# A change to a kernel

A Trainium2 kernel in Tile. Each change is traced through the code before it is run; then its result is given, and at the end why.

## The inputs

From the reference program:

~~~python
D_MODEL = 1024
BATCH = 1
SEQ = 512
DEPTH = 2
DEC_BATCH = 8
DEC_SEQ = 1
PAST_LEN = 2048
PAGE_SIZE = 128
N_A_LAYERS = DEPTH // 2
N_B_LAYERS = DEPTH - N_A_LAYERS
POOL_WINDOWS = (2, 4, 8, 16)
N_POOL_GROUPS = len(POOL_WINDOWS)
POOL_GROUP = D_MODEL // N_POOL_GROUPS
POOL_BUF = max(POOL_WINDOWS) - 1
HEAD_DIM = 64
N_HEADS = D_MODEL // HEAD_DIM
N_KV_HEADS = 4
GROUP = N_HEADS // N_KV_HEADS
KV_DIM = N_KV_HEADS * HEAD_DIM
WINDOW = 128
BLOCK = WINDOW
ROT_DIM = HEAD_DIM // 4
ROPE_THETA = 500000.0
D_FF = 2816
EPS = 1e-5
kernel_name = 'yoco_pool_swa_sink_macaron_step'
_drawn_inputs = setup_inputs
def setup_inputs(seed: int = 0) -> dict:
    key = jax.random.key(seed)
    ks = jax.random.split(key, 20)
    f32 = jnp.float32
    wb = min(WINDOW, PAST_LEN)
    nrm = lambda k, s, sc: jax.random.normal(k, s, f32) * sc
    return {
        'x_prompt': nrm(ks[0], (BATCH, SEQ, D_MODEL), 1.0),
        'x_sample': nrm(ks[1], (DEC_BATCH, DEC_SEQ, D_MODEL), 1.0),
        'state_pool': nrm(ks[2], (N_A_LAYERS, DEC_BATCH, POOL_BUF, D_MODEL), 1.0),
        'cache_k_win': nrm(ks[3], (DEC_BATCH, wb, N_KV_HEADS, HEAD_DIM), 1.0),
        'cache_v_win': nrm(ks[4], (DEC_BATCH, wb, N_KV_HEADS, HEAD_DIM), 1.0),
        'norm_g': 1.0 + nrm(ks[5], (DEPTH, 3, D_MODEL), 0.05),
        'ffn_w_gate': nrm(ks[6], (DEPTH, 2, D_MODEL, D_FF), D_MODEL ** -0.5),
        'ffn_w_up': nrm(ks[7], (DEPTH, 2, D_MODEL, D_FF), D_MODEL ** -0.5),
        'ffn_w_down': nrm(ks[8], (DEPTH, 2, D_FF, D_MODEL), D_FF ** -0.5),
        'pool_w': nrm(ks[9], (N_A_LAYERS, N_POOL_GROUPS, POOL_GROUP, POOL_GROUP), POOL_GROUP ** -0.5),
        'pool_scale': 1.0 + nrm(ks[10], (N_A_LAYERS, D_MODEL), 0.1),
        'kv_norm_g': 1.0 + nrm(ks[11], (D_MODEL,), 0.05),
        'w_kv': nrm(ks[12], (D_MODEL, 2 * KV_DIM), D_MODEL ** -0.5),
        'w_q': nrm(ks[13], (N_B_LAYERS, D_MODEL, N_HEADS * HEAD_DIM), D_MODEL ** -0.5),
        'w_o': nrm(ks[14], (N_B_LAYERS, N_HEADS * HEAD_DIM, D_MODEL), (N_HEADS * HEAD_DIM) ** -0.5),
        'attn_sinks': nrm(ks[15], (N_B_LAYERS, N_HEADS), 0.5),
        'final_norm_g': 1.0 + nrm(ks[16], (D_MODEL,), 0.05),
    }
def setup_inputs(seed=0):
    import zlib
    import numpy as np
    out = dict(_drawn_inputs(seed))
    spreads = {}
    factors = {'attn_sinks': 8.0}
    for name, (base, spread) in spreads.items():
        noise = np.random.default_rng([zlib.crc32(name.encode()), seed]).standard_normal(out[name].shape)
        drawn = base * np.exp(spread * noise) if base else spread * noise
        out[name] = __import__('jax').numpy.asarray(drawn.astype(out[name].dtype))
    for name, factor in factors.items():
        out[name] = (out[name] * factor).astype(out[name].dtype)
    return out
~~~

## The kernel

This version passes the check below. Parts that the changes do not touch are left out, as marked.

~~~python
import math
from contextlib import ExitStack
import numpy as np
import concourse.bass as bass
import concourse.tile as tile
from concourse import mybir
from concourse.masks import make_identity
from concourse._compat import with_exitstack
F32 = mybir.dt.float32
F32R = mybir.dt.float32r
I32 = mybir.dt.int32
AF = mybir.ActivationFunctionType
ALU = mybir.AluOpType
AX = mybir.AxisListType
P = 128
D = 1024
KT = 8
FF = 2816
SP = 512
NS = 8
TOK = SP + NS
TW = TOK + NS
H = TOK // 2
PARTS = (8, 8, 6)
LAG = 2
NPL = (3, 2, 2, 2)
HD = 64
NB = SP // P
WINS = (2, 4, 8, 16)
EPS = 1e-5
PAST = 2048
NEG = -1.0e30
C_MASK = 0
C_COS = C_MASK + 512
C_SIN = C_COS + TOK
C_SEL = C_SIN + TOK
C_AB = C_SEL + 32
C_END = C_AB + 2
B_G = 0
B_S = 512
B_T = 520
B_W = 776
# ... lines 43 to 78 left out
def rows(raw):
    return raw.rearrange("p k c -> p (k c)").rearrange("p (r k c) -> p r k c", r=2, k=KT)
class Weights:
    def __init__(self, nc, rawp, splp, chunks_ahead, ahead):
        self.nc, self.rawp, self.splp = nc, rawp, splp
        self.ca, self.ahead = chunks_ahead, ahead
        self.chunks, self.items = [], []
        self.nl = self.na = self.ns = self.ng = 0
        self.late = None
    def chunk(self, *dmas):
        self.chunks.append([list(dmas), None, None])
        return len(self.chunks) - 1
    def piece(self, ch, view):
        self.items.append([ch, view, None])
    def last(self):
        if self.late is not None:
            self.piece(*self.late)
            self.late = None
    def load(self, i):
        while self.nl <= min(i, len(self.chunks) - 1):
            self.begin(len(self.chunks[self.nl][0]))
            self.nl += 1
    def begin(self, n):
        c = self.chunks[self.nl]
        if c[1] is None:
            c[1] = self.rawp.tile([P, KT, 256], F32, tag="raw", name=f"raw{self.nl}")
        for f in c[0][:n]:
            f(c[1])
        c[0] = c[0][n:]
    def add_up(self, i):
        while self.na <= min(i, len(self.chunks) - 1):
            c = self.chunks[self.na]
            if c[2]:
                c[2](c[1])
            self.na += 1
    def sums(self, ch, again):
        G, V, tmp = self.nc.gpsimd, self.nc.vector, {}
        def blk(raw, r, c):
            return rows(raw)[:, r - 1, 4 * c - 4 : 4 * c, :]
        def loaded(raw):
            s1 = self.splp.tile([P, 4, P], F32, tag="S", name="S", bufs=4)
            tmp[1] = s1
            again(s1)
            G.dma_start(s1, blk(raw, 2, 2), accum_op=ALU.add)
            G.dma_start(blk(raw, 2, 1), blk(raw, 1, 1), accum_op=ALU.add)
        self.chunks[ch][2] = loaded
        def s2(raw):
            V.tensor_tensor(blk(raw, 1, 1), blk(raw, 1, 1), tmp[1], op=ALU.add)
            return blk(raw, 1, 1)
        def s4(raw):
            V.tensor_tensor(blk(raw, 1, 2), blk(raw, 1, 2), blk(raw, 1, 1), op=ALU.add)
            return blk(raw, 1, 2)
        self.piece(ch, lambda raw: blk(raw, 1, 1))
        self.piece(ch, lambda raw: tmp[1])
        self.last()
        self.piece(ch, s2)
        self.piece(ch, lambda raw: blk(raw, 1, 2))
        self.piece(ch, s4)
        self.piece(ch, lambda raw: blk(raw, 2, 1))
        self.late = (ch, lambda raw: blk(raw, 2, 2))
    def _split(self, i):
        nc = self.nc
        while self.ns <= min(i, len(self.items) - 1):
# ... lines 142 to 146 left out
            wh = self.splp.tile([P, 4, P], F32R, tag="wh", name="wh")
            wl = self.splp.tile([P, 4, P], F32R, tag="wl", name="wl")
# ... lines 149 to 159 left out
    def get(self):
        self._split(self.ng)
        w = self.items[self.ng][2]
        self.ng += 1
        return w
    def prefetch(self):
        self._split(self.ng - 1 + self.ahead)
@with_exitstack
def yoco_step(ctx, tc, ins, outs):
# ... lines 169 to 172 left out
    V, S, T = nc.vector, nc.scalar, nc.tensor
    cp = ctx.enter_context(tc.tile_pool(name="cp", bufs=1))
    big = ctx.enter_context(tc.tile_pool(name="big", bufs=8))
    rawp = ctx.enter_context(tc.tile_pool(name="rawp", bufs=3))
    splp = ctx.enter_context(tc.tile_pool(name="splp", bufs=6))
    psp = ctx.enter_context(tc.tile_pool(name="psp", bufs=4, space=bass.MemoryType.PSUM))
    cnt = [0]
    def duo():
        cnt[0] += 1
        return psp.tile([P, 2, 512], F32, tag="ps", name=f"ps{cnt[0]}")
    def ps():
        return duo()[:, 0, :]
    def pair(tags, shape, dtype=F32R):
        return tuple(big.tile(shape, dtype, tag=t, name=t) for t in tags)
    XX, TT, HH = ("xh", "xl"), ("th", "tl"), ("hh", "hl")
    def split(dst, src, scale=None):
        hi, lo = dst
        if scale is None:
            S.activation(hi, src, AF.Copy)
            V.tensor_tensor(lo, src, hi.bitcast(F32), op=ALU.subtract)
        else:
            S.activation(hi, src, AF.Copy, scale=scale)
            V.scalar_tensor_tensor(lo, src, scale, hi.bitcast(F32), op0=ALU.mult, op1=ALU.subtract)
    def later(ins):
        return tc.keep_in_program_order(ins)
    W = Weights(nc, rawp, splp, 2, 5)
    def ld(dst, src):
        return lambda raw: later(nc.sync.dma_start(dst(raw), src))
    def plain(ch, kt, col):
        n = (kt + 1) // 2
        for k0, k1 in ((0, n), (n, kt)):
            W.piece(ch, lambda raw, k0=k0, k1=k1: raw[:, k0:k1, col : col + P])
            W.last()
# ... lines 206 to 270 left out
                ]
            )
            for m in range(4):
                W.piece(ch, lambda raw, m=m: half(raw)[:, :, m * P : (m + 1) * P])
    plan_ffn(1, 1)
    ident = cp.tile([P, P], F32, name="ident")
    make_identity(nc, ident)
    ones = cp.tile([P, P], F32, name="ones")
    V.memset(ones, 1.0)
    means = cp.tile([P, P], F32, name="means")
    V.memset(means, 1.0 / D)
    acc = cp.tile([P, TW], F32, name="acc")
    V.memset(acc[:, TOK:], 0.0)
    x = [cp.tile([P, TOK], F32, name=f"x{k}") for k in range(KT)]
    gT = cp.tile([P, 72], F32, name="gT")
    def gcol(n, k):
        return gT[:, n * 8 + k : n * 8 + k + 1]
    N_KV, N_FIN, N_PS = 6, 7, 8
    r_tok = cp.tile([P, 8], F32, name="r_tok")
    R = cp.tile([P, TOK], F32, name="R")
    def hcols(t, hf):
        return t[:, hf * H : (hf + 1) * H]
    def halves(t):
        return t.rearrange("p (h c) -> p h c", h=2)
    def square(k, pool, tag, order=lambda ins: ins):
        sq = pool.tile([P, TOK], F32, tag=tag, name="sq", bufs=1 if tag == "rp0" else 2)
        S.activation(sq, x[k], AF.Square)
        if k == 0:
            order(V.tensor_copy(acc[:, :TOK], sq))
        else:
            order(V.tensor_tensor(acc[:, :TOK], acc[:, :TOK], sq, op=ALU.add))
    nsb = [4]
    def nb(tag):
        return nsb[0] if tag == "sb" else 1 if tag.startswith("rp") else 2
    def rstd_tok():
        pss = ps()
        for t in range(5):
            lo = t * P if t < 4 else 400
            T.matmul(pss[:, t : t + 1], acc[:, lo : lo + P], ones[:, 0:1], start=True, stop=True)
        v = cp.tile([P, 5], F32, tag="nv", name="nv")
        y = cp.tile([P, 5], F32, tag="ny", name="ny")
        t1 = cp.tile([P, 5], F32, tag="nt", name="nt")
        V.tensor_scalar(v, pss[:, :5], 1.0 / D, EPS, op0=ALU.mult, op1=ALU.add)
        V.tensor_scalar(y.bitcast(I32), v.bitcast(I32), 1, None, op0=ALU.arith_shift_right)
        V.tensor_scalar(y.bitcast(I32), y.bitcast(I32), -1.0, float(0x5F3759DF), op0=ALU.mult, op1=ALU.add)
        for it in range(3):
            V.tensor_tensor(t1, y, y, op=ALU.mult)
            V.scalar_tensor_tensor(t1, t1, -0.5, v, op0=ALU.mult, op1=ALU.mult)
            o = r_tok[:, :5] if it == 2 else y
            V.scalar_tensor_tensor(o, t1, 1.5, y, op0=ALU.add, op1=ALU.mult)
    def rstd_all(pool, tags):
        v = pool.tile([P, TOK], F32, tag=tags[0], name="v", bufs=nb(tags[0]))
        y = pool.tile([P, TOK], F32, tag=tags[1], name="y", bufs=nb(tags[1]))
        pss = duo()
        for hf in range(2):
            T.matmul(pss[:, hf, :H], means, hcols(acc, hf), start=True, stop=True)
        later(V.tensor_scalar(halves(v), pss[:, :, :H], EPS, None, op0=ALU.add))
        S.activation(y, v, AF.Abs_reciprocal_sqrt)
        V.scalar_tensor_tensor(v, v, -0.5, y, op0=ALU.mult, op1=ALU.mult)
        V.tensor_tensor(v, v, y, op=ALU.mult)
        return V.scalar_tensor_tensor(R, v, 1.5, y, op0=ALU.add, op1=ALU.mult)
    def terms(w, xx):
        return ((w[0], xx[0]), (w[0], xx[1]), (w[1], xx[0]))
    def mm(w, kk, mov, banks, first, last, halves=(0, 1)):
        for i, (a, b) in enumerate(terms(w, mov)):
            for hf in halves:
                T.matmul(
                    banks[:, hf, :H],
                    a[:, kk, :],
                    hcols(b, hf),
                    start=(first and i == 0),
                    stop=(last and i == 2),
                )
    def mm_tile(mov, banks, prefetch=True):
        nk = len(mov)
        n = (nk + 1) // 2
        for k0, k1 in ((0, n), (n, nk)):
            w = W.get()
            if prefetch:
                W.prefetch()
            for k in range(k0, k1):
                mm(w, k - k0, mov[k], banks, k == 0, k == nk - 1)
    def product(mov, bank, more=False):
        w = W.get()
        W.prefetch()
        for kk in range(4):
            for i, (a, b) in enumerate(terms(w, mov[kk])):
                T.matmul(
                    bank[:, :H],
                    a[:, kk, :],
                    b,
                    start=(not more and kk == 0 and i == 0),
                    stop=(kk == 3 and i == 2),
                    skip_group_check=more,
                )
    def hidden(g, hs):
        hp = pair(hs.tags, [P, TOK])
        split(hp, g)
        hs.append(hp)
    class Hidden(list):
        def __init__(self, tags):
            self.tags = tags
    def plain_tile(tmp, mov, hs, hooks):
        pg, pu = duo(), duo()
        for k0 in (0, 4):
            for banks in (pg, pu):
                w = W.get()
                W.prefetch()
                for k in range(k0, k0 + 4):
                    mm(w, k - k0, mov[k], banks, k == 0, k == KT - 1)
                if hooks:
                    hooks.pop(0)()
        g = tmp.tile([P, TOK], F32, tag="g", name="g")
        t = tmp.tile([P, TOK], F32, tag="t", name="t")
        V.tensor_tensor(halves(g), pg[:, :, :H], halves(R), op=ALU.mult)
        S.activation(t, g, AF.Silu)
        V.scalar_tensor_tensor(halves(g), pu[:, :, :H], -1.0, halves(t), op0=ALU.mult, op1=ALU.mult)
        hidden(g, hs)
    unfinished = []
    def finish():
        if unfinished:
            unfinished.pop()()
    def strassen_tile(tmp, xx, tt, hs):
        B = lambda src, ks, hf: [tuple(hcols(z, hf) for z in src[k]) for k in ks]
        lo, up = range(4), range(4, 8)
        g = tmp.tile([P, TOK], F32, tag="g", name="g")
        t = tmp.tile([P, TOK], F32, tag="t", name="t")
        sa = tmp.tile([P, TOK], F32, tag="sa", name="sa")
        sb = tmp.tile([P, H], F32, tag="sb", name="sb", bufs=nsb[0])
        a, c = duo()[:, 0, :], duo()
        product(B(xx, lo, 0), a)
        S.copy(hcols(sa, 0), a[:, :H])
        product(B(tt, lo, 0), c[:, 1, :])
        S.copy(sb, c[:, 1, :H])
        finish()
        product(B(tt, lo, 1), a, True)
        S.copy(hcols(sa, 1), a[:, :H])
        product(B(xx, up, 0), c[:, 0, :])
        product(B(xx, up, 1), c[:, 1, :], True)
        V.tensor_tensor(halves(g), halves(sa), c[:, :, :H], op=ALU.add)
        V.tensor_tensor(g, g, R, op=ALU.mult)
        S.activation(t, g, AF.Silu)
        product(B(tt, up, 0), a, True)
        V.tensor_tensor(sb, sb, a[:, :H], op=ALU.add)
        def rest():
            V.tensor_tensor(hcols(g, 1), sb, hcols(t, 1), op=ALU.mult)
            product(B(tt, up, 1), a, True)
            V.tensor_tensor(hcols(g, 0), a[:, :H], hcols(t, 0), op=ALU.mult)
            hidden(g, hs)
        unfinished.append(rest)
    def sums(tmp, n, tt):
        for k in range(4):
            xa = tmp.tile([P, TOK], F32, tag="sa", name="xa")
            xb = tmp.tile([P, TOK], F32, tag="sa", name="xb")
            for kk, xn in ((k, xa), (k + 4, xb)):
                S.activation(xn, x[kk], AF.Copy, scale=gcol(n, kk))
            t12 = tmp.tile([P, TOK], F32, tag="sb", name="t12", bufs=nsb[0])
            t34 = tmp.tile([P, TOK], F32, tag="sb", name="t34", bufs=nsb[0])
            b11, b12, b21, b22 = hcols(xa, 0), hcols(xa, 1), hcols(xb, 0), hcols(xb, 1)
            t1, t2, t3, t4 = hcols(t12, 0), hcols(t12, 1), hcols(t34, 0), hcols(t34, 1)
            later(V.tensor_tensor(t1, b11, b12, op=ALU.subtract))
            V.scalar_tensor_tensor(t2, t1, -1.0, b22, op0=ALU.mult, op1=ALU.subtract)
            tt[k] = pair(TT, [P, TOK])
            split(tt[k], t12)
            yield
            V.tensor_tensor(t3, b22, b12, op=ALU.subtract)
            V.scalar_tensor_tensor(t4, t2, -1.0, b21, op0=ALU.mult, op1=ALU.subtract)
            tt[k + 4] = pair(TT, [P, TOK])
            split(tt[k + 4], t34)
            yield
    def ffn(fi, tmp, mov, hooks, tt, tags, after, before_last=None):
        j = 0
        for pi, n in enumerate(PARTS):
            last = pi == len(PARTS) - 1
            hs = Hidden(tags)
            for _ in range(n):
                if j < NPL[fi]:
                    plain_tile(tmp, mov, hs, hooks)
                else:
                    while hooks:
                        hooks.pop(0)()
                    strassen_tile(tmp, mov, tt, hs)
                j += 1
            nk = (n + 1) // 2
            for m0 in range(0, KT, 2):
                banks = {m: duo() for m in (m0, m0 + 1)}
                if m0 == 0:
                    late = []
                    for m in (0, 1):
                        for k0, k1 in ((0, nk), (nk, n)):
                            w = W.get()
                            for k in range(k0, min(k1, n - 1)):
                                mm(w, k - k0, hs[k], banks[m], k == 0, False)
                            finish()
                        late.append((w, m))
                    for w, m in late:
                        mm(w, n - 1 - nk, hs[n - 1], banks[m], False, True)
                    W.prefetch()
                for m in (m0, m0 + 1):
                    if m0:
                        mm_tile(hs, banks[m])
                    u = tmp.tile([P, TOK], F32, tag="sb", name="u", bufs=nsb[0])
                    V.tensor_tensor(halves(u), banks[m][:, :, :H], halves(R), op=ALU.mult)
                    V.scalar_tensor_tensor(x[m], u, -0.5, x[m], op0=ALU.mult, op1=ALU.add)
                    if last:
                        if before_last is not None:
                            next(before_last, None)
                        after(m)
    def ff_pool():
        return tc.tile_pool(name="ff", bufs=2)
    def deferred(n, tmp, tag, tags, lst, w=TOK):
        def f(k):
            z = pair(tags, [P, w])
            split(tuple(a[:, :TOK] for a in z), x[k], gcol(n, k))
            lst.append(z)
            square(k, tmp, tag)
        return f
    def start_hooks(tmp, n, tt):
        steps = sums(tmp, n, tt)
        step = lambda: next(steps, None)
        return [lambda: None, lambda: rstd_all(tmp, ("sb", "sb"))] + [step] * 8
    mov1 = []
    with ff_pool() as tmp:
        grow = tmp.tile([72, P], F32, tag="g", name="grow")
        nc.scalar.dma_start(grow[0:48, :], norm_g.rearrange("l n (k p) -> (l n k) p", p=P))
        xs = [big.tile([NS, 512], F32, tag=t, name="xs") for t in HH]
        for i in range(2):
            nc.scalar.dma_start(xs[i], x_sample[:, 0, i * 512 : (i + 1) * 512])
        nc.scalar.dma_start(grow[48:56, :], kv_norm_g.rearrange("(k p) -> k p", p=P))
        nc.scalar.dma_start(grow[56:64, :], final_norm_g.rearrange("(k p) -> k p", p=P))
        nc.scalar.dma_start(grow[64:72, :], pool_scale.rearrange("l (k p) -> (l k) p", p=P))
        sinks = cp.tile([P, 64], F32, name="sinks")
        nsinks = cp.tile([P, 64], F32, name="nsinks")
        sink_s = cp.tile([P, 2], F32, name="sink_s")
        sraw = cp.tile([P, 16], F32, name="sraw")
        xv = x_prompt[0].rearrange("(b p) c -> p b c", p=P)
        xt = {}
        for c in range(4):
            for b2 in range(2):
                xt[c, b2] = big.tile([P, 2, 256], F32, tag=TT[b2], name="xt")
                eng = nc.scalar if b2 and c < 2 else nc.sync
                later(eng.dma_start(xt[c, b2], xv[:, 2 * b2 : 2 * b2 + 2, c * 256 : (c + 1) * 256]))
            if c in (0, 2):
                W.begin(2)
        W.load(2)
        mov0, tt = [], {}
        for k in range(KT):
            if k == 0:
                pg = duo()
                T.transpose(pg[:, 0, :72], grow, ident[:72, :72])
                S.copy(gT, pg[:, 0, :72])
                px = pg[:, 1, :]
                for i in range(KT):
                    o = px[:, i * NS : (i + 1) * NS]
                    T.transpose(o, xs[i // 4][:, (i % 4) * P : (i % 4 + 1) * P], ident[:NS, :NS])
            pk = ps()
            for b in range(NB):
                src = xt[k // 2, b // 2][:, b % 2, (k % 2) * P : (k % 2 + 1) * P]
                T.transpose(pk[:, b * P : (b + 1) * P], src, ident)
            V.tensor_copy(x[k][:, SP:TOK], px[:, k * NS : (k + 1) * NS])
            if k % 2:
# ... lines 532 to 540 left out
        sel = cp.tile([P, 34], F32, name="sel")
        sts = cp.tile([P, KT, NS], F32, name="sts")
        def pool_prep():
            wp3 = pool_w[0].rearrange("g (k p) c -> p (g k) c", p=P)
            def raw(shape, src):
                r = splp.tile(shape, F32, tag="S", name="pr", bufs=4)
                nc.scalar.dma_start(r, src)
                return r
            st = [raw([120, 512], state_pool[0, :, :, i * 512 : (i + 1) * 512].rearrange("b r c -> (b r) c")) for i in (0, 1)]
            nc.scalar.dma_start(sel, consts[:, C_SEL : C_SEL + 34])
            pst = ps()
            for k in range(KT):
                T.matmul(
                    pst[:, k * NS : (k + 1) * NS],
                    st[k // 4][:, (k % 4) * P : (k % 4 + 1) * P],
                    sel[:120, (k // 2) * NS : (k // 2 + 1) * NS],
                    start=True,
                    stop=True,
                )
            V.tensor_copy(sts, pst[:, : KT * NS].rearrange("p (k s) -> p k s", k=KT))
            yield
            raws = []
            for i in range(4):
                raws.append(raw([P, 2, 256], wp3[:, 2 * i : 2 * i + 2, :]))
            for i in range(4):
                prep["w", i] = pair(TT, [P, 2, 256])
                split(prep["w", i], raws[i])
                raws.append(raw([P, 512], bands[:, i, :512]))
                yield
            for i in range(4):
                G = big.tile([P, B_T], F32R, tag="th", name="G")
                S.activation(G[:, :512], raws[4 + i], AF.Copy)
                prep["G", i] = G
                raws.append(raw([P, B_W - 512], bands[:, i, 512:]))
            yield
            for i in range(4):
                S.activation(prep["G", i][:, 512:], raws[8 + i][:, : B_T - 512], AF.Copy)
                bt = big.tile([P, 2, 256], F32R, tag="tl", name="bt")
                split((bt[:, 0, :], bt[:, 1, :]), raws[8 + i][:, B_T - 512 :])
                prep["T", i] = bt
                if i % 2:
                    yield
        ffn(0, tmp, mov0, start_hooks(tmp, 0, tt), tt, HH, deferred(1, tmp, "g", XX, mov1, TW), pool_prep())
    with tc.tile_pool(name="pm", bufs=2) as pm:
        for k in range(KT):
            split(tuple(z[:, TOK:TW] for z in mov1[k]), sts[:, k, :])
        tok0 = (0, 128, 256, 384, 400)
        r5 = pm.tile([P, 1], F32, name="r5", bufs=1)
        def zt(gi):
            pd = duo()
            banks = [pd[:, 0, :], pd[:, 1, :], ps()]
            wh, wl = prep["w", gi]
            views = []
            for tau in range(5):
                o = banks[tau // 2][:, (tau % 2) * 256 : (tau % 2) * 256 + 256]
                views.append(o)
                n = 0
                for kk in range(2):
                    xh, xl = mov1[2 * gi + kk]
                    s = slice(tok0[tau], tok0[tau] + P)
                    for a, b in ((xh, wh), (xh, wl), (xl, wh)):
                        T.matmul(o, a[:, s], b[:, kk, :], start=(n == 0), stop=(n == 5))
                        n += 1
            return views
        def zt_evac(views):
            zh = pm.tile([P, 5, 256], F32R, tag="zh", name="zh")
            zl = pm.tile([P, 5, 256], F32R, tag="zl", name="zl")
            for tau in range(5):
                split((zh[:, tau, :], zl[:, tau, :]), views[tau], r_tok[:, tau : tau + 1] if tau < 4 else r5)
            return zh, zl
        def band(gi, zz):
            zh, zl = zz
            Gt, (th, tl) = prep["G", gi], (prep["T", gi][:, 0, :], prep["T", gi][:, 1, :])
            G = lambda c: Gt[:, B_G + c : B_G + c + 256]
            for mi in range(2):
                m = 2 * gi + mi
                c = slice(mi * P, (mi + 1) * P)
                pd = duo()
                po, pso = pd[:, 0, :], pd[:, 1, :]
                pl = [(0, zh, th), (0, zl, th), (0, zh, tl), (1, zh, G(0)), (1, zl, G(0))]
                pr = [(1, zh, G(256)), (1, zl, G(256)), (2, zh, G(128)), (2, zl, G(128)), (3, zh, G(0)), (3, zl, G(0))]
                for half, lst in ((0, pl), (1, pr)):
                    for i, (tau, z, b) in enumerate(lst):
# ... lines 624 to 642 left out
        mov2 = []
        hx = pm.tile([P, KT, P], F32, name="hx", bufs=1)
        for k in range(KT):
            S.activation(hx[:, k, 0:120], x[k][:, 400:520], AF.Copy, scale=gcol(1, k))
        z0 = zt(0)
        rstd_tok()
        z1 = zt(1)
        V.tensor_scalar(r5, r_tok[:, 4:5], sel[:, 32:33], sel[:, 33:34], op0=ALU.mult, op1=ALU.add)
        e0 = zt_evac(z0)
        z2 = zt(2)
# ... lines 653 to 660 left out
        for m in range(KT):
            square(m, pm, "sq", later)
        for a in range(2):
            pt = ps()
            for k in range(4):
                T.transpose(pt[:120, k * P : (k + 1) * P], hx[:, a * 4 + k, 0:120], ident)
            hrow = splp.tile([120, 512], F32, tag="S", name="hrow", bufs=4)
            S.activation(hrow, pt[:120, :], AF.Copy, scale=r_tok[:120, 4:5])
            cols = slice(a * 512, (a + 1) * 512)
            nc.gpsimd.dma_start(pool_prompt[0, 0, :, cols], hrow[97:112, :])
            nc.gpsimd.dma_start(pool_sample[0, :, 14, cols], hrow[112:120, :])
    movk = []
    with ff_pool() as tmp:
        later(nc.sync.dma_start(pool_sample[0, :, 0:14, :], state_pool[0, :, 1:15, :]))
        for dst, src in ((k_win_s, cache_k), (v_win_s, cache_v)):
            later(
                nc.sync.dma_start(
                    dst[:, 0:127].rearrange("b s g d -> b s (g d)"), src[:, 1:128].rearrange("b s g d -> b s (g d)")
                )
            )
        later(nc.sync.dma_start(sraw, attn_sinks.broadcast_to([P, 16])))
        for b in range(NS):
            later(nc.sync.dma_start(sink_s[b * 16 : (b + 1) * 16, 0:1], attn_sinks.rearrange("l h -> h l")))
        tt = {}
        ffn(1, tmp, mov2, start_hooks(tmp, 2, tt), tt, HH, deferred(N_KV, tmp, "g", XX, movk))
    kvs = ExitStack()
    kvp = kvs.enter_context(tc.tile_pool(name="kvp", bufs=1))
    kT = [kvp.tile([P, TOK], F32, tag="kT", name=f"kT{g}", bufs=2) for g in range(2)]
    vtok = kvp.tile([P, NB, 256], F32, name="vtok")
    knew = kvp.tile([NS, 256], F32, name="knew")
    vnew = kvp.tile([NS, 256], F32, name="vnew")
    swap = [i + 8 if i < 8 else i - 8 if i < 16 else i for i in range(32)]
    def rope(out, banks, cosr, sinr, pool, tags):
        n = 1 if tags[0] == "rp0" else 2
        raw = pool.tile([P, TOK], F32, tag=tags[0], name="rp0", bufs=n)
        sw = pool.tile([P, TOK], F32, tag=tags[1], name="rp1", bufs=n)
        S.copy(halves(raw), banks[:, :, :H])
        V.tensor_tensor(halves(out), banks[:, :, :H], halves(cosr), op=ALU.mult)
        V.stream_shuffle(sw, raw, swap)
        V.tensor_tensor(sw, sw, sinr, op=ALU.mult)
        V.tensor_tensor(out, out, sw, op=ALU.add)
    mov4 = []
    nsb[0] = 3
    with ff_pool() as tmp:
        s4 = sinks.rearrange("p (g i b e) -> p g i b e", g=2, i=4, b=4)
        sr = sraw.rearrange("p (g e i) -> p g i e", g=2, e=2)
        for b in range(4):
            for g in range(2):
                V.tensor_copy(s4[:, g, :, b, :], sr[:, g])
        V.tensor_scalar(nsinks, sinks, -1.0, None, op0=ALU.mult)
        V.tensor_scalar(sink_s[:, 1:2], sink_s[:, 0:1], -1.0, None, op0=ALU.mult)
        cs = rawp.tile([P, 2, TOK], F32, tag="raw", name="cs")
        nc.scalar.dma_start(cs.rearrange("p a t -> p (a t)"), consts[:, C_COS : C_COS + 2 * TOK])
        def kv_pass(after):
            banks = [duo() for _ in range(2)]
            for k0 in (0, 4):
                ws = [W.get(), W.get()]
                W.prefetch()
                for k in range(k0, k0 + 4):
                    for w, bk in zip(ws, banks):
                        mm(w, k - k0, movk[k], bk, k == 0, k == KT - 1)
                    after(k)
            return banks
        def during_k(k):
            if k == 1:
                rstd_all(tmp, ("sb", "sb"))
        mov3, tt = [], {}
        steps = sums(tmp, 3, tt)
        def during_v(k):
            mov3.append(pair(HH, [P, TOK]))
            split(mov3[k], x[k], gcol(3, k))
            if k >= 4:
                next(steps)
        kb = kv_pass(during_k)
        for i in range(2):
# ... lines 736 to 739 left out
        vT = [tmp.tile([P, TOK], F32, tag="g", name="vT") for g in range(2)]
        for g in range(2):
            V.tensor_tensor(halves(vT[g]), vb[g][:, :, :H], halves(R), op=ALU.mult)
        def outputs():
            win = tmp.tile([P, 256], F32, tag="t", name="win")
            pk = ps()
            for g in range(2):
                T.transpose(pk[:, g * P : (g + 1) * P], kT[g][:, 384:512], ident)
                T.transpose(pk[:NS, 256 + g * P : 256 + (g + 1) * P], kT[g][:, SP:], ident)
            S.copy(win, pk[:, :256])
            S.copy(knew, pk[:NS, 256:512])
            nc.gpsimd.dma_start(k_win_p[0].rearrange("s g d -> s (g d)"), win)
            nc.gpsimd.dma_start(k_win_s[:, 127].rearrange("b g d -> b (g d)"), knew)
            for b2 in range(2):
                pv = ps()
                for b in (2 * b2, 2 * b2 + 1):
                    for g in range(2):
                        o = (b % 2) * 256 + g * P
                        T.transpose(pv[:, o : o + P], vT[g][:, b * P : (b + 1) * P], ident)
                S.copy(vtok[:, 2 * b2 : 2 * b2 + 2, :], pv.rearrange("p (b c) -> p b c", b=2))
            nc.gpsimd.dma_start(v_win_p[0].rearrange("s g d -> s (g d)"), vtok[:, 3, :])
            pvs = ps()
            for g in range(2):
                T.transpose(pvs[:NS, g * P : (g + 1) * P], vT[g][:, SP:], ident)
            S.copy(vnew, pvs[:NS, :256])
            nc.gpsimd.dma_start(v_win_s[:, 127].rearrange("b g d -> b (g d)"), vnew)
        step = lambda: next(steps, None)
        hooks = [step, outputs] + [step] * 4
        ffn(2, tmp, mov3, hooks, tt, XX, deferred(4, tmp, "g", HH, mov4))
    nsb[0] = 4
    mov5, mov6 = [], []
    with tc.tile_pool(name="at", bufs=2) as at:
        cst = at.tile([P, 512], F32, name="cst", bufs=1)
# ... lines 773 to 776 left out
        kc = rawp.tile([P, NS, 256], F32, tag="raw", name="kc")
        vc = [splp.tile([P, 2, 256], F32, tag="S", name="vc", bufs=4) for _ in range(4)]
# ... lines 779 to 783 left out
        qz = at.tile([P, 2, 2, 4, NS], F32, name="qz", bufs=1)
        nc.gpsimd.memset(qz, 0.0)
        oS = at.tile([P, KT, NS], F32, name="oS", bufs=1)
        oT = [big.tile([P, SP], F32, tag="th", name="oT") for t in range(KT)]
# ... lines 788 to 791 left out
        for b2 in range(2):
            vv.append(pair(("tl", "tl"), [P, 2, 256]))
            split(vv[b2], vtok[:, 2 * b2 : 2 * b2 + 2, :])
        def q_half(banks, k0):
            w = W.get()
            W.prefetch()
            for k in range(k0, k0 + 4):
                mm(w, k - k0, mov4[k], banks, k == 0, k == KT - 1)
        def q_evac(t, banks):
            qT = at.tile([P, TOK], F32, tag="qT", name="qT", bufs=1)
            rope(qT, banks, cosq, sinq, at, ("rp0", "rp1"))
            qq = pair(XX, [P, SP])
            split(qq, qT[:, :SP])
            for e in range(2):
                rows = slice(e * 64, e * 64 + 64)
                V.tensor_copy(qz[rows, t // 4, e, t % 4, :], qT[rows, SP:])
            return qq
        class Unit:
            def __init__(self, t, h):
                self.t, self.h = t, h
                self.bs = (2 * h, 2 * h + 1)
# ... lines 813 to 827 left out
            def softmax(self):
                c0 = self.t * 8 + self.h * 4
                mx, nm, es, den = (at.tile([P, 4], F32, tag=n, name=n) for n in ("mx", "nm", "es", "den"))
                self.sms = []
                for bi, b in enumerate(self.bs):
                    if (2 * self.t + self.h) % 3 < 2:
                        sm = at.tile([P, 512], F32, tag="sm", name="sm", bufs=4)
                    else:
                        sm = kvp.tile([P, TOK], F32, tag="kT", name="sm", bufs=2)
# ... lines 837 to 862 left out
            def turn(self):
                self.pts = []
                both = duo()
                for bi, b in enumerate(self.bs):
                    kts = (0,) if b == 0 else (0, 1)
                    pt = both[:, bi, :]
                    for kt in kts:
                        for e in range(2):
                            T.transpose(
                                pt[:, kt * 256 + e * P : kt * 256 + (e + 1) * P],
                                self.sms[bi][:, e * 256 + kt * P : e * 256 + (kt + 1) * P],
                                ident,
                            )
                    n = len(kts) * 256
                    pp = pair(XX, [P, 512])
                    split(tuple(z[:, :n] for z in pp), pt[:, :n])
                    self.pts.append(pp)
            def values(self):
                gp = self.t // 4
                po = ps()
                for bi, b in enumerate(self.bs):
                    kts = (0,) if b == 0 else (0, 1)
                    pth, ptl = self.pts[bi]
                    n = 0
# ... lines 887 to 901 left out
                for e in range(2):
                    rows = slice(e * 64, e * 64 + 64)
                    dst = oT[self.t][rows, self.bs[0] * P : (self.bs[1] + 1) * P].rearrange("p (b q) -> p b q", b=2)
                    S.copy(dst, po3[rows, :, e, :])
        qb, qq = {}, {}
        def q_part(t, h):
            if h == 0:
                qb[t] = duo()
            q_half(qb[t], 4 * h)
        for h in (0, 1):
            q_part(0, h)
        rstd_all(at, ("rp0", "rp1"))
        q_part(1, 0)
        q_part(1, 1)
        for tab in (cosq, sinq):
            V.scalar_tensor_tensor(tab, tab, 0.125, R, op0=ALU.mult, op1=ALU.mult)
        for h in (0, 1):
            q_part(2, h)
        qq[0] = q_evac(0, qb[0])
        q_parts = {1: [(3, 0), (3, 1)]}
        q_evacs = {0: 1, 1: 2, 2: 3}
        for t in range(4, KT):
            q_parts[2 * t - 6], q_parts[2 * t - 5] = [(t, 0)], [(t, 1)]
            q_evacs[2 * t - 5] = t
        prT = at.tile([P, P], F32, name="prT", bufs=1)
        def turn_keys(b):
            pk = ps()
            for g in range(2):
                T.transpose(pk[:, g * P : (g + 1) * P], kc[:, b, g * P : (g + 1) * P], ident)
            S.copy(kc[:, b, :], pk[:, :256])
        def sample_scores(pd, bs):
            for b in bs:
                for g in range(2):
                    c0 = b * 16 + g * 8
                    T.matmul(
                        pd[:, 0, c0 : c0 + 8],
                        kc[:, b, g * P : (g + 1) * P],
                        qz[:, g, :, :, b],
                        start=True,
                        stop=True,
                    )
        def sample_softmax(pd):
            sT = at.tile([P, P], F32, name="sT", bufs=1)
            V.tensor_copy(sT, pd[:, 0, :P])
            T.transpose(pd[:, 1, :P], sT, ident)
            smx = at.tile([P, 4], F32, name="smx", bufs=1)
            pr = at.tile([P, P], F32, name="pr", bufs=1)
            V.tensor_reduce(smx[:, 0:1], pd[:, 1, :P], axis=AX.X, op=ALU.max)
            V.scalar_tensor_tensor(smx[:, 1:2], smx[:, 0:1], -1.0, sink_s[:, 1:2], op0=ALU.mult, op1=ALU.min)
            S.activation(pr, pd[:, 1, :P], AF.Exp, bias=smx[:, 1:2], accum_out=smx[:, 2:3])
            S.activation(smx[:, 3:4], sink_s[:, 0:1], AF.Exp, bias=smx[:, 1:2])
            V.tensor_tensor(smx[:, 2:3], smx[:, 2:3], smx[:, 3:4], op=ALU.add)
            V.reciprocal(smx[:, 2:3], smx[:, 2:3])
            V.tensor_scalar(pr, pr, smx[:, 2:3], None, op0=ALU.mult)
            return pr
        def sample_values(pd, pr, bs):
            if bs[0] == 0:
                T.transpose(pd[:, 0, :P], pr, ident)
# ... lines 960 to 978 left out
        def o_split():
            t = len(mov5)
            z = pair(HH, [P, TOK])
            split(tuple(a[:, :SP] for a in z), oT[t])
            mov5.append(z)
        def o_samples(t):
            split(tuple(a[:, SP:TOK] for a in mov5[t]), oS[:, t, :])
        parts = {}
        def o_part(m, k0, halves_=(0, 1), after=None):
            if m not in parts:
                parts[m] = duo(), W.get()
                W.prefetch()
            bank, w = parts[m]
            for k in range(k0, k0 + 4):
                mm(w, k - k0, mov5[k], bank, k == k0, k == k0 + 3, halves_)
            if halves_[-1] == 1:
                V.tensor_tensor(halves(x[m]), bank[:, :, :H], halves(x[m]), op=ALU.add)
                del parts[m]
                if after is not None:
                    after(m)
# ... lines 999 to 1010 left out
        for n in range(2 * KT + LAG):
# ... lines 1012 to 1027 left out
            if n >= 11:
                while len(mov5) < (n - LAG + 1) // 2:
                    o_split()
                    if n > 13:
                        o_samples(len(mov5) - 1)
            if n == 13:
                for t in range(len(mov5)):
                    o_samples(t)
        after_o = deferred(5, at, "rp0", XX, mov6)
        for m in range(KT):
            o_part(m, 4, after=after_o)
    kvs.close()
    with ff_pool() as tmp:
        tt, yt = {}, {}
        def turn(k, xg):
            pd = duo()
            pa, pb = pd[:, 0, :], pd[:, 1, :]
            for t in range(4):
                T.transpose(pa[:, t * P : (t + 1) * P], xg[:, t * P : (t + 1) * P], ident)
            T.transpose(pb[:120, :P], xg[:, 400:520], ident)
            for t in range(5):
                n = P if t < 4 else 120
                if k % 4 == 0:
                    yt[t, k // 4] = big.tile([P, 512], F32, tag=XX[k // 4], name="yt")
                dst = yt[t, k // 4][:n, (k % 4) * P : (k % 4 + 1) * P]
                src = pa[:, t * P : (t + 1) * P] if t < 4 else pb[:120, :P]
                if t % 2:
                    S.copy(dst, src)
                else:
                    V.tensor_copy(dst, src)
        waiting = []
        def final_after(k):
            square(k, tmp, "g")
            xg = tmp.tile([P, TOK], F32, tag="t", name="xg")
            S.activation(xg, x[k], AF.Copy, scale=gcol(N_FIN, k))
            if waiting:
                turn(*waiting.pop())
            waiting.append((k, xg))
        ffn(3, tmp, mov6, start_hooks(tmp, 5, tt), tt, HH, final_after)
        turn(*waiting.pop())
        rstd_tok()
        for t in range(5):
            n = P if t < 4 else 120
            for a in range(2):
                y = yt[t, a][:n, :]
                if a:
                    S.activation(y, y, AF.Copy, scale=r_tok[:n, t : t + 1])
                else:
                    V.tensor_scalar(y, y, r_tok[:n, t : t + 1], None, op0=ALU.mult)
                cols = slice(a * 512, (a + 1) * 512)
                eng = nc.sync if a else nc.scalar
                if t < 4:
                    eng.dma_start(y_prompt[0, t * P : (t + 1) * P, cols], y)
                else:
                    eng.dma_start(y_sample[:, 0, cols], yt[t, a][112:120, :])
_INS = ['x_prompt', 'x_sample', 'state_pool', 'cache_k_win', 'cache_v_win', 'norm_g', 'ffn_w_gate', 'ffn_w_up',
        'ffn_w_down', 'pool_w', 'pool_scale', 'kv_norm_g', 'w_kv', 'w_q', 'w_o', 'attn_sinks', 'final_norm_g']
_OUTS = [((1, 512, 1024), 'float32'), ((8, 1, 1024), 'float32'), ((1, 1, 15, 1024), 'float32'),
         ((1, 8, 15, 1024), 'float32'), ((1, 128, 4, 64), 'float32'), ((1, 128, 4, 64), 'float32'),
         ((8, 128, 4, 64), 'float32'), ((8, 128, 4, 64), 'float32')]
def kernel(**inputs):
    import concourse.bacc as _bacc
    import concourse.tile as _tile
    from concourse.bass_utils import run_bass_kernel_spmd as _run
    nc = _bacc.Bacc("TRN2", target_bir_lowering=False, num_devices=1)
    arrays, args = {}, []
    c, band = shape_constants()
    given = {name: np.ascontiguousarray(inputs[name]) for name in _INS}
    given["consts"], given["bands"] = c, band
    for name, a in given.items():
        arrays[f"in_{name}_dram"] = a
        args.append(nc.dram_tensor(f"in_{name}_dram", a.shape, mybir.dt.from_np(a.dtype), kind="ExternalInput").ap())
    outs = []
    for i, (shape, dtype) in enumerate(_OUTS):
        dt = mybir.dt.from_np(np.dtype(dtype))
        outs.append(nc.dram_tensor(f"out_{i}_dram", shape, dt, kind="ExternalOutput").ap())
# ... lines 1104 to 1108 left out
~~~

## The check

Each version is built for the chip and then run in the instruction-level simulator with its race detector on. The run must end, and the outputs must be finite and agree with the reference within bounds. A version can fail by a data race, a semaphore race, a deadlock, NaN or inf, wrong values, a read of memory that it has not written, or a refusal by the build. The simulator fills memory that was never written with NaN and refuses most reads of bytes that still belong to an earlier tile. Tile gives a tile its slot at its first write; tiles of one tag take their slots in the order in which the code first writes them, while other ready work may be reordered; a deadlock over slots is found when the kernel is built. The race detector takes semaphore waits and drains, with what follows from them, as order. Queue order serves between TensorE's matmuls and transposes, except in the row-tile case below; on another engine it does not order a compute instruction's write after an earlier compute instruction's read, whatever the distance. It also counts as data races, when nothing orders them, two engines on one PSUM bank and 32-partition quadrant, reads included; two matmuls from different row tiles of one tiling mode into one bank and quadrant; and two Pool instructions in which different Q7 cores both read or both write the same 16 partitions, the cores being counted from each operand's start partition. A wait on an engine's compute instruction covers its earlier compute instructions. Most reads of SBUF or PSUM bytes last written under another tensor's name are refused, padding included.

## Change 1, to the kernel above

~~~diff
--- before.py
+++ after.py
@@ -277,8 +277,6 @@
     make_identity(nc, ident)
     ones = cp.tile([P, P], F32, name="ones")
     V.memset(ones, 1.0)
-    means = cp.tile([P, P], F32, name="means")
-    V.memset(means, 1.0 / D)
     acc = cp.tile([P, TW], F32, name="acc")
     V.memset(acc[:, TOK:], 0.0)
     x = [cp.tile([P, TOK], F32, name=f"x{k}") for k in range(KT)]
@@ -299,18 +297,18 @@
             order(V.tensor_copy(acc[:, :TOK], sq))
         else:
             order(V.tensor_tensor(acc[:, :TOK], acc[:, :TOK], sq, op=ALU.add))
+    pss_ = [None]
     nsb = [4]
-    def nb(tag):
-        return nsb[0] if tag == "sb" else 1 if tag.startswith("rp") else 2
     def rstd_tok():
-        pss = ps()
+        pss_[0] = duo()
+        pss = pss_[0][:, 0, :]
         for t in range(5):
             lo = t * P if t < 4 else 400
             T.matmul(pss[:, t : t + 1], acc[:, lo : lo + P], ones[:, 0:1], start=True, stop=True)
         v = cp.tile([P, 5], F32, tag="nv", name="nv")
         y = cp.tile([P, 5], F32, tag="ny", name="ny")
         t1 = cp.tile([P, 5], F32, tag="nt", name="nt")
-        V.tensor_scalar(v, pss[:, :5], 1.0 / D, EPS, op0=ALU.mult, op1=ALU.add)
+        later(V.tensor_scalar(v, pss[:, :5], 1.0 / D, EPS, op0=ALU.mult, op1=ALU.add))
         V.tensor_scalar(y.bitcast(I32), v.bitcast(I32), 1, None, op0=ALU.arith_shift_right)
         V.tensor_scalar(y.bitcast(I32), y.bitcast(I32), -1.0, float(0x5F3759DF), op0=ALU.mult, op1=ALU.add)
         for it in range(3):
@@ -318,17 +316,15 @@
             V.scalar_tensor_tensor(t1, t1, -0.5, v, op0=ALU.mult, op1=ALU.mult)
             o = r_tok[:, :5] if it == 2 else y
             V.scalar_tensor_tensor(o, t1, 1.5, y, op0=ALU.add, op1=ALU.mult)
-    def rstd_all(pool, tags):
-        v = pool.tile([P, TOK], F32, tag=tags[0], name="v", bufs=nb(tags[0]))
-        y = pool.tile([P, TOK], F32, tag=tags[1], name="y", bufs=nb(tags[1]))
-        pss = duo()
-        for hf in range(2):
-            T.matmul(pss[:, hf, :H], means, hcols(acc, hf), start=True, stop=True)
-        later(V.tensor_scalar(halves(v), pss[:, :, :H], EPS, None, op0=ALU.add))
-        S.activation(y, v, AF.Abs_reciprocal_sqrt)
-        V.scalar_tensor_tensor(v, v, -0.5, y, op0=ALU.mult, op1=ALU.mult)
-        V.tensor_tensor(v, v, y, op=ALU.mult)
-        return V.scalar_tensor_tensor(R, v, 1.5, y, op0=ALU.add, op1=ALU.mult)
+    def rstd_all():
+        pr, pr2 = pss_[0][:, 1, :], pss_[0][:, 0, 8 : 8 + NS]
+        for t in range(4):
+            T.matmul(
+                pr[:, t * P : (t + 1) * P], r_tok[:, t : t + 1].broadcast_to([P, P]), ident, start=True, stop=True
+            )
+        T.matmul(pr2, r_tok[:, 4:5].broadcast_to([P, P]), ident[:, 112:120], start=True, stop=True)
+        S.copy(R[:, :SP], pr)
+        S.copy(R[:, SP:], pr2)
     def terms(w, xx):
         return ((w[0], xx[0]), (w[0], xx[1]), (w[1], xx[0]))
     def mm(w, kk, mov, banks, first, last, halves=(0, 1)):
@@ -370,6 +366,11 @@
     class Hidden(list):
         def __init__(self, tags):
             self.tags = tags
+    copied, there = [], [False]
+    def known():
+        there[0] = True
+        while copied:
+            copied.pop(0)()
     def plain_tile(tmp, mov, hs, hooks):
         pg, pu = duo(), duo()
         for k0 in (0, 4):
@@ -382,10 +383,20 @@
                     hooks.pop(0)()
         g = tmp.tile([P, TOK], F32, tag="g", name="g")
         t = tmp.tile([P, TOK], F32, tag="t", name="t")
-        V.tensor_tensor(halves(g), pg[:, :, :H], halves(R), op=ALU.mult)
-        S.activation(t, g, AF.Silu)
-        V.scalar_tensor_tensor(halves(g), pu[:, :, :H], -1.0, halves(t), op0=ALU.mult, op1=ALU.mult)
-        hidden(g, hs)
+        if not there[0]:
+            S.copy(halves(g), pg[:, :, :H])
+            S.copy(halves(t), pu[:, :, :H])
+            def rest():
+                V.tensor_tensor(g, g, R, op=ALU.mult)
+                S.activation(g, g, AF.Silu)
+                V.scalar_tensor_tensor(g, t, -1.0, g, op0=ALU.mult, op1=ALU.mult)
+                hidden(g, hs)
+            copied.append(rest)
+        else:
+            V.tensor_tensor(halves(g), pg[:, :, :H], halves(R), op=ALU.mult)
+            S.activation(t, g, AF.Silu)
+            V.scalar_tensor_tensor(halves(g), pu[:, :, :H], -1.0, halves(t), op0=ALU.mult, op1=ALU.mult)
+            hidden(g, hs)
     unfinished = []
     def finish():
         if unfinished:
@@ -433,7 +444,7 @@
             tt[k] = pair(TT, [P, TOK])
             split(tt[k], t12)
             yield
-            V.tensor_tensor(t3, b22, b12, op=ALU.subtract)
+            later(V.tensor_tensor(t3, b22, b12, op=ALU.subtract))
             V.scalar_tensor_tensor(t4, t2, -1.0, b21, op0=ALU.mult, op1=ALU.subtract)
             tt[k + 4] = pair(TT, [P, TOK])
             split(tt[k + 4], t34)
@@ -485,10 +496,18 @@
             lst.append(z)
             square(k, tmp, tag)
         return f
-    def start_hooks(tmp, n, tt):
+    def start_hooks(tmp, n, tt, late):
         steps = sums(tmp, n, tt)
         step = lambda: next(steps, None)
-        return [lambda: None, lambda: rstd_all(tmp, ("sb", "sb"))] + [step] * 8
+        there[0] = False
+        none = lambda: None
+        def norm():
+            rstd_tok()
+            step()
+        def norm_all():
+            rstd_all()
+            known()
+        return [none] * late + [norm, none, norm_all] + [step] * 7
     mov1 = []
     with ff_pool() as tmp:
         grow = tmp.tile([72, P], F32, tag="g", name="grow")
@@ -580,7 +599,7 @@
                 prep["T", i] = bt
                 if i % 2:
                     yield
-        ffn(0, tmp, mov0, start_hooks(tmp, 0, tt), tt, HH, deferred(1, tmp, "g", XX, mov1, TW), pool_prep())
+        ffn(0, tmp, mov0, start_hooks(tmp, 0, tt, 2), tt, HH, deferred(1, tmp, "g", XX, mov1, TW), pool_prep())
     with tc.tile_pool(name="pm", bufs=2) as pm:
         for k in range(KT):
             split(tuple(z[:, TOK:TW] for z in mov1[k]), sts[:, k, :])
@@ -682,7 +701,7 @@
         for b in range(NS):
             later(nc.sync.dma_start(sink_s[b * 16 : (b + 1) * 16, 0:1], attn_sinks.rearrange("l h -> h l")))
         tt = {}
-        ffn(1, tmp, mov2, start_hooks(tmp, 2, tt), tt, HH, deferred(N_KV, tmp, "g", XX, movk))
+        ffn(1, tmp, mov2, start_hooks(tmp, 2, tt, 2), tt, HH, deferred(N_KV, tmp, "g", XX, movk))
     kvs = ExitStack()
     kvp = kvs.enter_context(tc.tile_pool(name="kvp", bufs=1))
     kT = [kvp.tile([P, TOK], F32, tag="kT", name=f"kT{g}", bufs=2) for g in range(2)]
@@ -695,7 +714,7 @@
         raw = pool.tile([P, TOK], F32, tag=tags[0], name="rp0", bufs=n)
         sw = pool.tile([P, TOK], F32, tag=tags[1], name="rp1", bufs=n)
         S.copy(halves(raw), banks[:, :, :H])
-        V.tensor_tensor(halves(out), banks[:, :, :H], halves(cosr), op=ALU.mult)
+        V.tensor_tensor(out, raw, cosr, op=ALU.mult)
         V.stream_shuffle(sw, raw, swap)
         V.tensor_tensor(sw, sw, sinr, op=ALU.mult)
         V.tensor_tensor(out, out, sw, op=ALU.add)
@@ -723,7 +742,9 @@
             return banks
         def during_k(k):
             if k == 1:
-                rstd_all(tmp, ("sb", "sb"))
+                rstd_tok()
+            if k == 3:
+                rstd_all()
         mov3, tt = [], {}
         steps = sums(tmp, 3, tt)
         def during_v(k):
@@ -910,8 +931,9 @@
             q_half(qb[t], 4 * h)
         for h in (0, 1):
             q_part(0, h)
-        rstd_all(at, ("rp0", "rp1"))
+        rstd_tok()
         q_part(1, 0)
+        rstd_all()
         q_part(1, 1)
         for tab in (cosq, sinq):
             V.scalar_tensor_tensor(tab, tab, 0.125, R, op0=ALU.mult, op1=ALU.mult)
@@ -1063,7 +1085,7 @@
             if waiting:
                 turn(*waiting.pop())
             waiting.append((k, xg))
-        ffn(3, tmp, mov6, start_hooks(tmp, 5, tt), tt, HH, final_after)
+        ffn(3, tmp, mov6, start_hooks(tmp, 5, tt, 1), tt, HH, final_after)
         turn(*waiting.pop())
         rstd_tok()
         for t in range(5):
~~~

### Trace

1. The hunks in order.
 - `means` is dropped from `cp`.
 - `nb` is dropped. `pss_` now keeps the duo of `rstd_tok`, and the `v` instruction there is wrapped in `later`.
 - `rstd_all` becomes five matmuls that spread `r_tok` into bank 1 and columns 8:16 of bank 0 of that duo, plus two ScalarE copies into `R`.
 - `copied`, `there` and `known` are added. `plain_tile` copies its banks to `g` and `t` while the norm is unknown.
 - `t3` in `sums` gets `later`.
 - `start_hooks` takes `late`; the callers pass 2, 2 and 1.
 - `rope` multiplies `raw` instead of the banks.
 - `during_k` and the q section call `rstd_tok` and then `rstd_all`.

2. Removed names. The printed users of `means` and `nb` were inside the old `rstd_all`. The old `rstd_all` was called from `start_hooks`, `during_k` and the q section, and all three are changed. The old function also took slots of "sb", "rp0" and "rp1". Without it fewer tiles compete for those tags, and `rope` and `square` still size "rp0" at 1. Nothing new grows in SBUF; `cp` loses 512 bytes per partition.

3. Index check of the new `R`. Out is `lhsT.T @ rhs`. With lhsT[k,p] = r_tok[k,t] for every p and rhs the identity, out[p,j] = r_tok[j,t].
 - For t=0, columns 0:128 get tokens 0 to 127. For t=3, columns 384:512 get tokens 384 to 511.
 - Tile 4 of `rstd_tok` starts at token 400, so tokens 512 to 519 are rows 112 to 119. `ident[:, 112:120]` picks exactly those, 8 columns for `R[:, SP:]`.
 - The whole column 4 enters the sum, rows 120 to 127 included. Is one of them NaN? These rows come from `acc[:, 520:528]`, set by `V.memset(acc[:, TOK:], 0.0)`, and `square` writes only `:TOK`. So v = EPS, r is about 316, and 316 times 0 is 0. Finite.

4. Operand legality. The stationary operand is a step-0 broadcast of one fp32 column with partitions on dim 0. The Trainium skill takes partitions from dim 0 and treats each later dim as an element step along the partition; a step of 0 fits that form. Both matmul inputs are F32, as in `acc` against `ones`. Bank 1 receives four 128-column outputs, 2048 bytes in all, exactly one bank. `pr2` is 8 columns in bank 0. Both copies out are ScalarE reads of PSUM into SBUF, each within one bank.

5. Do bits or banks collide in the kept duo? Each matmul has start and stop, so no open sum can be lost. The Trainium skill says `first_mm` clears bits, not data, so columns 0:5 and earlier blocks stay intact. VectorE reads `pss[:, :5]` for `v`. `pr2` needs `r_tok`, which follows from `v`, so TensorE writes bank 0 only after that read. ScalarE reads `pr` and `pr2` after the matmuls through a tracked dependency. No two engines meet unordered on bank 0 or 1.

6. PSUM slots, late = 2 (calls 0 and 1). `psp` has four duos.
 - Tile 0 holds `pg`, `pu`. The hook list is none, none, norm, none, norm_all, then seven steps. Hook 2 runs after the second `pg` half and takes a third duo. Hook 3 is empty.
 - `S.copy(halves(g), pg...)` and the copy of `pu` need no `R`, so both duos come free without the norm.
 - Tile 1 writes its `pg` in the fourth duo. Then hook 4 is `norm_all`, which finishes the kept duo. Its `pu` takes the slot of the first `pg`, released by the copy.
 Could the kept duo be waited on by its own release? The matmuls of `rstd_all` into it wait on `r_tok`, which needs `acc`, the earlier matmuls against `ones` in `rstd_tok` and VectorE work. No cycle.

7. late = 1 (call 3). The hooks are none, norm, none, norm_all. All four fall in tile 0, so `there[0]` is True before the evacuation. `copied` stays empty and the ordinary path uses `R`. Three duos are live. For call 2 `start_hooks` is not called; `there` is still True from call 1, and `R` comes from `during_k`.

8. Order and count of hidden tiles. In calls 0 and 1 tile 0 appends `rest`, and `known()` runs it in tile 1's first hook, before tile 1 reaches its own `hidden`. So hs[0] is tile 0 and hs[1] is tile 1. `rest` closes over its own `g`, `t`, `hs`. Those hold one slot each of "g" and "t" with two bufs, and tile 1's are first written after `rest`.
 Values: silu(gate·R), then `t * -1 * g`, equal to the old `pu * -1 * silu`. The in-place `g` instructions are element for element.

9. Steps of `sums`. `norm` takes one and seven remain: 8 yields for k = 0..3. Call 0 pops 12 hooks over three plain tiles, the list's length of 12. Call 1 pops 8, and `while hooks` empties four more before the first `strassen_tile`. Call 3 has 11: eight popped, then three. All of `tt[0..7]` exist before use.

10. `later` on `t3` and on `v`. It only holds them in program order. `t3` needs `xa`, `xb` and an "sb" slot, each freed by earlier code, and `t1` of the next k already comes after it in slot order. In the kv pass "sb" has three bufs: `t12`, `t34` and the next `t12`, whose last readers free them in turn. The chain points backwards only.

11. kv pass. Two bank duos are live, `rstd_tok` at k=1 adds a third, and `rstd_all` at k=3 closes it. The old `R` was read by `u` of call 1; Tile tracks the write after those reads. `r_tok` was last read by `hrow` in the pool part, earlier in code and also tracked. The lines that follow `kb` are left out; their banks are handled by `rope`.

12. `rope`. `S.copy(halves(raw), banks)` writes all of `raw`, 2·260 = 520 columns, and `V.tensor_tensor(out, raw, cosr)` reads the same values flat. `raw` is only read afterwards, by `stream_shuffle`. Both SBUF inputs start at partition 0 as full-height tiles. The values are unchanged.

13. q section. qb[0], the kept duo, qb[1] and qb[2] make four. The kept duo closes before qb[2]. `q_evac(0)` frees qb[0]. The tables are scaled by `R` only after `rstd_all` in code, a tracked read after write.

14. Pool part and end. `rstd_tok` alone takes one duo, as `ps()` did. Its last reader is the `v` instruction, and `later` there follows only earlier V work. z0 and z1 take two each, and the second duo of z1 waits for the short-lived one or z0, both able to finish.

15. Forecast. No fault was met. The riskiest new access is the write of `pr2` into bank 0 after VectorE's read, and the dependency through `r_tok` closes it. The remaining doubt is the acceptance of the broadcast stationary operand and the left-out lines. A pass is expected.

Verdict before the run: it passes the check (chance of passing: 80 in 100).

### Result

The version passed the check. It also gave the right result on a Trainium2 chip.

## Why change 1 passed

A near version produced NaN or inf:

~~~text
NonfiniteError: dt.float32@x0_81_set:[[520, 128], [1, 520]]_acted has 128 nonfinite elements, 0.19230769230769232%
~~~

From that version to this one (the hunks that bear on the fault; 13 others are left out):

~~~diff
--- before.py
+++ after.py
@@ -319,15 +317,13 @@
             o = r_tok[:, :5] if it == 2 else y
             V.scalar_tensor_tensor(o, t1, 1.5, y, op0=ALU.add, op1=ALU.mult)
-    def rstd_all(pool, tags):
-        v = pool.tile([P, TOK], F32, tag=tags[0], name="v", bufs=nb(tags[0]))
-        y = pool.tile([P, TOK], F32, tag=tags[1], name="y", bufs=nb(tags[1]))
-        pss = duo()
-        for hf in range(2):
-            T.matmul(pss[:, hf, :H], means, hcols(acc, hf), start=True, stop=True)
-        later(V.tensor_scalar(halves(v), pss[:, :, :H], EPS, None, op0=ALU.add))
-        S.activation(y, v, AF.Sqrt)
-        V.scalar_tensor_tensor(v, v, -0.5, y, op0=ALU.mult, op1=ALU.mult)
-        V.tensor_tensor(v, v, y, op=ALU.mult)
-        return V.scalar_tensor_tensor(R, v, 1.5, y, op0=ALU.add, op1=ALU.mult)
+    def rstd_all():
+        pr, pr2 = pss_[0][:, 1, :], pss_[0][:, 0, 8 : 8 + NS]
+        for t in range(4):
+            T.matmul(
+                pr[:, t * P : (t + 1) * P], r_tok[:, t : t + 1].broadcast_to([P, P]), ident, start=True, stop=True
+            )
+        T.matmul(pr2, r_tok[:, 4:5].broadcast_to([P, P]), ident[:, 112:120], start=True, stop=True)
+        S.copy(R[:, :SP], pr)
+        S.copy(R[:, SP:], pr2)
     def terms(w, xx):
         return ((w[0], xx[0]), (w[0], xx[1]), (w[1], xx[0]))
~~~

The new `R` can break most easily in its source. It must be 1/sqrt of the mean square, finite and in token order.

`rstd_all` only spreads `r_tok`, which `rstd_tok` builds from the `0x5F3759DF` seed and three steps of (1.5 - 0.5·v·y²)·y. That recurrence, in the code, comes close to 1/sqrt(v) in its few steps only when its seed approximates 1/sqrt(v). A matmul against `ident` then turns r_tok[j,t] into columns 128t+j. `ident[:, 112:120]` picks tokens 512 to 519, since 400+112 = 512. The identity sum runs over all 128 rows, so a NaN in a tail row would spread; `V.memset(acc[:, TOK:], 0.0)` keeps rows 120 to 127 finite.

The near version applied one such step to `S.activation(y, v, AF.Sqrt)`. Its result is (1.5 - 0.5·v²)·sqrt(v): 1 at v = 1, but -13 at v = 4. Likely the residual stream then grew from norm to norm until it overflowed. The message reports 128 nonfinite elements of 520·128 = 66560 under a label that holds `x0` and ends in `_acted`, which fits one token across 128 partitions; it names no instruction. This change deletes that block. The kernel before the change was protected by `AF.Abs_reciprocal_sqrt`, a seed of the right kind.

The trace in hindsight. The forecast was right. Step 3 decided most of it: it proved the order and finiteness of the spread `R`, but took `r_tok` as a correct reciprocal root without testing the seed and its three iterations.

Step 11 is false: "`r_tok` was last read by `hrow` in the pool part". After that, `norm` in call 1 rewrites `r_tok`, and the `rstd_all` matmuls of call 1 read it before the kv pass. Tile tracks that read too, so the conclusion stands.

Steps 10 and 14 guess how `later` orders instructions; `tc.keep_in_program_order` is not explained in the code. Step 12 rests on left-out lines for `cosq`. The pass settles the broadcast stationary operand, the slot order and those left-out lines for this kernel; the chip run separately shows the right result.

To carry over. When a change moves a reciprocal square root to another source, check that the seed fed to (1.5 - 0.5·v·y²)·y approximates 1/sqrt(v), and that every row summed by a spreading identity matmul is finite.
